# A change to a kernel

A Trainium2 kernel in raw Bass. Each change is traced through the code before it is run; then its result is given, and at the end why.

## The inputs

From the reference program:

~~~python
D_MODEL = 2048
BATCH = 1
SEQ = 256
DEPTH = 1
EPS = 1e-6
BLOCK = 128
NEG_INF = -1e30
MLA_HEADS = 8
MLA_NOPE = 128
MLA_ROPE = 64
MLA_V = 128
MLA_Q_RANK = 512
MLA_KV_RANK = 256
MLA_QK = MLA_NOPE + MLA_ROPE
ROPE_THETA = 10000.0
SWA_HEADS = 16
SWA_KV_HEADS = 2
SWA_HD = 64
SWA_GROUP = SWA_HEADS // SWA_KV_HEADS
WINDOW = 128
N_BUCKETS = 32
MAX_DISTANCE = 128
PEER_HEADS = 8
PEER_NKEYS = 128
PEER_N = PEER_NKEYS * PEER_NKEYS
PEER_DQ = 256
PEER_TOPK = 16
PEER_CHUNK = 64
MLA_OUT = MLA_HEADS * MLA_V
SWA_OUT = SWA_HEADS * SWA_HD
MIX_WIDTH = MLA_OUT + SWA_OUT
IN_SPLITS = (MLA_Q_RANK, MLA_KV_RANK, MLA_ROPE, SWA_HEADS * SWA_HD, SWA_KV_HEADS * SWA_HD, SWA_KV_HEADS * SWA_HD)
IN_COLS = sum(IN_SPLITS)
GRID_W = 64
DA_HEADS = 4
DA_HEAD_DIM = 128
DA_WIDTH = DA_HEADS * 2 * DA_HEAD_DIM
Q_BLOCK = 128
NA_HEADS = 8
NA_HEAD_DIM = 128
NA_WIDTH = NA_HEADS * NA_HEAD_DIM
NA_KH_MAX = 8
NA_KW = 16
D_FF = 4 * D_MODEL
N_BRANCHES = 2
IN_COLS_2 = sum(IN_SPLITS_2)
def setup_inputs(seed=0):
    out = dict(first_inputs(seed))
    for name, value in second_inputs(seed + 1).items():
        if name != "x":
            out[name + "_2"] = value
    return out
def setup_inputs(seed=0):
    import zlib
    import numpy as np
    out = dict(_drawn_inputs(seed))
    spreads = {}
    factors = {'swa_sinks': 2.759, 'lam_k1_2': 64.0, 'na_rpb_2': 4.796, 'lam_k2_2': 3.724}
    for name, (base, spread) in spreads.items():
        noise = np.random.default_rng([zlib.crc32(name.encode()), seed]).standard_normal(out[name].shape)
        drawn = base * np.exp(spread * noise) if base else spread * noise
        out[name] = __import__('jax').numpy.asarray(drawn.astype(out[name].dtype))
    for name, factor in factors.items():
        out[name] = (out[name] * factor).astype(out[name].dtype)
    return out
~~~

## The kernel

This version passes the check below. Parts that the changes do not touch are left out, as marked.

~~~python
import numpy as np
NPIECE = 1024
def threshold_rows():
    import math
    thr = [float(b) for b in range(17)]
    for j in range(1, 16):
        thr.append(float(math.ceil(16.0 * 8.0 ** (j / 16.0) - 1e-9)))
    thr[0] = -3.0e38
    return np.array(thr, np.float32)
def constants():
    p = np.arange(128)
    c = np.zeros((128, 882), np.float32)
# ... lines 13 to 30 left out
def build(nc, D, out):
# ... lines 32 to 40 left out
    with ExitStack() as ctx:
# ... lines 42 to 56 left out
        Y = sb("Y", [128, 2, 2048])
# ... lines 58 to 66 left out
        PS = ctx.enter_context(nc.psum_tensor("PS", [128, 8, 512], f32))
# ... lines 68 to 73 left out
        Yf = Y[:, :, :].rearrange("p t n -> p (t n)")
# ... lines 75 to 86 left out
        OH = [Y[:, i, 1024:2048].rearrange("p (k q) -> p k q", k=8) for i in range(2)]
# ... lines 88 to 92 left out
        qlat, qtmp = Y[:, :, 0:512], Y[:, :, 512:1024]
# ... lines 94 to 96 left out
        OM, OS = Y[:, :, 0:1024], Y[:, :, 1024:2048]
        ps3 = [M[:, 10240 + 512 * i:10752 + 512 * i] for i in range(3)]
        VM = row2(0, 2048, Rf)
        SC = Y[:, :, :].rearrange("p t (h n) -> p t h n", h=16)
# ... lines 101 to 136 left out
        order = []
        def plan(name, first, n):
            order.extend((name, i) for i in range(first, first + n))
# ... lines 140 to 174 left out
        def walk(steps):
            count, latest, passed = {}, {}, {}
            def go(step, *a):
                if step in steps:
                    steps[step](*a)
            def up(engine, name):
                count[name] = count.get(name, 0) + 1
                latest[engine] = (sem(name), count[name])
                return latest[engine]
# ... lines 184 to 194 left out
            def fresh(engine, *toks):
                need = {}
                for s, v in flat(toks):
                    if v > max(passed.get((engine, s.name), 0), need.get(s.name, (s, 0))[1]):
                        need[s.name] = (s, v)
                for name, (s, v) in need.items():
                    passed[engine, name] = v
                return list(need.values())
# ... lines 203 to 205 left out
            def stat(n):
                a = n_st[0]
                n_st[0] += n
                assert n_st[0] <= NST, n_st
                return ST[:, a:a + n]
# ... lines 211 to 244 left out
                        active.append(units.pop(0))
                    for g in list(active):
                        if next(g, 1) == 1:
                            active.remove(g)
                    yield
            accs = Slots([0, 1])
            misc = Slots([4, 5, 6, 7])
            PT = Slots([0, 1])
            halves = Slots([TMP[:, 0:512], TMP[:, 512:1024]])
            def lend_banks():
                for _ in range(2):
                    pair, free = take(accs)
                    misc.give(2 * pair, free)
                    misc.give(2 * pair + 1, free)
            def return_banks():
                free = {b: f for b, f in misc.free}
                assert len(free) == 8
                misc.free[:] = [(b, f) for b, f in misc.free if b >= 4]
                for pair in range(2):
                    accs.give(pair, free[2 * pair], free[2 * pair + 1])
            at, n_split, n_load = [0], [0], [0]
            def ensure_split(i):
                while n_split[0] <= min(i, len(order) - 1):
                    n = n_split[0]
                    while n_load[0] <= min(n + NR - 1, len(order) - 1):
                        go("load_piece", n_load[0])
                        n_load[0] += 1
                    go("split", n)
                    up("ACT", "hi_split")
                    up("DVE", "lo_split")
                    n_split[0] += 1
            def piece(name, k, ahead=NH - 1):
                n = at[0]
                assert order[n] == (name, k), (order[n], name, k)
                ensure_split(n + ahead)
                at[0] += 1
                return n, fresh("PE", (s_lo, n + 1))
            def used_up():
                last = up("PE", "piece_used")
                if at[0] < len(order):
                    ensure_split(at[0] + NH - 2)
                return last
            def gemm(name, first, kts, lh, ll, ltok, step_idle=1, hold=0, mid=False, lead=LEAD):
                pair, free = take(accs)
                b = [banks[2 * pair], banks[2 * pair + 1]]
                n = kts // 2
                for c in range(n):
                    while len(ltok) < (min(c + lead, n) if c >= hold else c + 1):
                        step(0)
                    i, low = piece(name, first + c)
                    high = fresh("PE", (s_hi, i + 1))
                    if mid:
                        go("mm", i, b, c, n, lh, ll, high, low, fresh("PE", ltok[c], free), (0,))
                        step(step_idle)
                        go("mm", i, b, c, n, lh, ll, [], [], [], (1,))
                    else:
                        go("mm", i, b, c, n, lh, ll, high, low, fresh("PE", ltok[c], free))
                    last = used_up()
                    if c < n - 1:
                        step(step_idle)
                return pair, b, last
            def gemm_rows(name, first, kts, lh, ll, ltok, after):
                pair, free = take(accs)
                b = [banks[2 * pair], banks[2 * pair + 1]]
                n = kts // 2
                for c in range(n - 3):
                    while len(ltok) < min(c + LEAD, n):
                        step(0)
                    i, low = piece(name, first + c)
                    go("mm", i, b, c, n, lh, ll, fresh("PE", (s_hi, i + 1)), low, fresh("PE", ltok[c], free))
                    used_up()
                    step()
                while len(ltok) < n:
                    step(0)
                held = [(piece(name, first + c, n - 1 - c), c) for c in range(n - 3, n)]
                for t in range(2):
                    go("mm_rows", [(i, c, split if t == 0 else []) for (i, split), c in held], t, b, n, lh, ll,
                       fresh("PE", ltok, free))
                    if t == 0:
                        last = up("PE", "rows_done")
# ... lines 325 to 332 stand in the diff
                taken = [take(accs) for _ in units]
                for c in range(4):
                    while len(toks) < min(2 * c + lead, 8):
                        step(0)
                    for n, (u, (pair, free)) in enumerate(zip(units, taken)):
                        i, low = piece(name, 4 * u + c)
                        high = fresh("PE", (s_hi, i + 1))
                        b = [banks[2 * pair], banks[2 * pair + 1]]
                        go("mm_wide", i, b, c, both, high, low, fresh("PE", toks[2 * c:2 * c + 2], free))
                        last = used_up()
                        if c == 3:
                            post(u, pair, last)
                        elif n < len(units):
                            step()
            def transposed(srcs, bank, *toks):
                go("transpose", srcs, bank, fresh("PE", toks))
                return up("PE", "transposed")
            def trans_split(src, kts, hi, lo, gcol, toks, free, done, pause=True):
                for k0 in range(0, kts, 2):
                    bank, bfree = yield from wait_for(misc)
                    tk = transposed([src(k0 + i, t) for i in range(2) for t in range(2)], bank, toks, bfree)
                    if pause:
                        yield
                    g = None if gcol is None else [gcol(k0), gcol(k0 + 1)]
                    wa = fresh("ACT", tk, free)
                    th = up("ACT", "x_hi")
                    wv = fresh("DVE", th, free)
                    go("x_split", bank, hi(k0, 2), lo(k0, 2), g, wa, wv)
                    low = up("DVE", "x_lo")
                    misc.give(bank, low)
                    done.append(low)
                    yield
            def norm_stat(ssp, F, toks):
                ss, r = stat(2), stat(2)
                go("norm_stat", ssp, ss, F, r, fresh("DVE", toks))
                return r, up("DVE", "root")
            def norm_part(ssp, F, toks):
                s, part = stat(2), stat(2)
                go("norm_part", ssp, s, part, F, fresh("DVE", toks))
                return part, up("DVE", "norm_part")
            def norm_row(ss, F, r, part, toks):
                go("norm_row", ss, F, r, part, fresh("DVE", toks))
                return up("DVE", "row_root")
            def late_stat(ssp, F, toks, delay):
                ss, r, box = stat(2), stat(2), []
                def later():
                    for _ in range(delay):
                        yield
                    go("norm_stat", ssp, ss, F, r, fresh("DVE", toks))
                    box.append(up("DVE", "root"))
                tasks.append(later())
                return r, box
            def late_squares(src, junk, F, toks, delay):
                ss, r, box = stat(2), stat(2), []
                def later():
                    for _ in range(delay):
                        yield
                    wa, ta = fresh("ACT", toks), up("ACT", "row_square")
                    go("row_squares", src(0), src(1), junk(0), junk(1), ss, F, r, wa, fresh("DVE", toks), fresh("DVE", ta))
                    box.append(up("DVE", "root"))
                tasks.append(later())
                return r, box
            def turned_rows(ready, hi, lo, g0, free, done):
                for j in range(4):
                    while len(ready) <= j:
                        yield
                    yield from trans_split(lambda kt, t: R[:, t, 512 * j + 128 * kt:512 * j + 128 * kt + 128], 4,
                                           lambda kt, m: hi(4 * j + kt, m), lambda kt, m: lo(4 * j + kt, m),
                                           lambda kt: GC[:, g0 + 4 * j + kt:g0 + 4 * j + kt + 1], ready[j], free, done)
            def head_norm(x, U, L, mul, toks, box):
                while len(halves.free) < 2:
                    yield
                t1 = [f for _, f in halves.free]
                halves.free.clear()
                tmp = TMP[:, 0:2 * U * L].rearrange("p (t u l) -> p t u l", t=2, u=U)
                go("head_square", tmp, x, fresh("ACT", toks, t1))
                ta = up("ACT", "head_square")
                yield
                ss, r = stat(2 * U), stat(2 * U)
                go("head_sum", tmp, U, ss, fresh("DVE", ta))
# ... lines 413 to 431 left out
            def attend(scores, U, nk, scale, sink, pslots, blocks, pv, finish, combine=None, per_head=None, added=None, slack=0):
# ... lines 433 to 435 left out
                m, nm, sm, ri = stat(U), stat(U), stat(U), stat(U)
# ... lines 437 to 451 left out
                if sink is not None:
                    es, ee = stat(U), stat(U)
# ... lines 454 to 457 left out
                if combine is not None:
                    go("row_inv", sm, ee, ri, fresh("DVE", te, t4))
                    tr = up("DVE", "row_inv")
                    te = combine(ps, ri, [te, tr])
# ... lines 462 to 481 left out
                if combine is None:
                    go("row_inv", sm, ee, ri, fresh("DVE", t_exp, t4))
                    tr = up("DVE", "row_inv")
                yield
                misc.give(bank, finish(bank, ri, [tk, tr]))
# ... lines 487 to 489 left out
            BD = stat(128)
            go("prime", stat(2))
# ... lines 492 to 502 left out
            CS = stat(128).rearrange("p (c t j) -> p c t j", c=2, t=2)
            t_rope, t_steps = [], []
            def rope_angles():
# ... lines 506 to 508 left out
                go("angles", stat(2), fresh("DVE", t_pos, t_freq, [f for _, f in free]))
# ... lines 510 to 520 left out
            ssx = stat(8).rearrange("p (t c) -> p t c", t=2)
# ... lines 522 to 530 left out
            ss_x, rx, t_rx = stat(2), stat(2), []
# ... lines 532 to 577 left out
            ensure_split(0)
# ... lines 579 to 681 left out
            rq, rk = stat(16).rearrange("p (t h) -> p t h", t=2), stat(16).rearrange("p (t h) -> p t h", t=2)
            ssq, ssk = stat(32).rearrange("p (a t h) -> p a t h", a=2, t=2), stat(16).rearrange("p (t h) -> p t h", t=2)
            sspe = stat(2)
# ... lines 685 to 701 left out
            def q_rope(ts, te, j):
                tr = []
                for t in range(2):
# ... lines 705 to 710 left out
                    tr.append(rope(ts[:, t, :].rearrange("p (u c h) -> p u c h", u=8, c=2), 8, 32, CS[:, 0, t], CS[:, 1, t],
                                   [a, t_rope, x_read], Y[:, 0, 1024:2048]))
# ... lines 713 to 715 left out
                yield from trans_split(lambda kt, t: ts[:, t, 128 * kt:128 * kt + 128], 4, hl(AH, 8), hl(AL, 8),
                                       None, tr, a_free, qt_done)
# ... lines 718 to 723 left out
            def k_nope(ts, te, j):
                h = slice(4 * j, 4 * j + 4)
# ... lines 726 to 745 left out
            def k_rope():
# ... lines 747 to 749 left out
                for t in range(2):
                    go("gain_row", kpe[:, t, :], gk, fresh("DVE", t_kpe, t_gr, t_rk, latest["ACT"]))
                    w = up("DVE", "gained")
                    a.append(rope(kpe[:, t, :].rearrange("p (u c h) -> p u c h", u=1, c=2), 1, 32, CS[:, 0, t], CS[:, 1, t],
                                  [w, t_rope, x_read], Y[:, 0, 1024:2048]))
                    yield
                for d, hi, lo, free_d in ((1, odd(BH), odd(BL), kv_free), (0, hl(AH, 12), hl(AL, 12), a_free)):
# ... lines 757 to 760 left out
                    tr = up("DVE", "kpe_spread")
# ... lines 762 to 764 left out
                    yield from trans_split(lambda kt, t: ts[:, t, 128 * kt:128 * kt + 128], 4, hi, lo, None, tr, free_d,
# ... lines 766 to 849 left out
            everything = everyone()
            go("reload_x", fresh("POOL", everything))
# ... lines 852 to 857 left out
            def row_factor(x, toks, delay=0):
                ss, r, box = stat(2), stat(2), []
                def later():
                    for _ in range(delay):
                        yield
                    for t in range(2):
                        go("group_squares", x, t, ss, fresh("ACT", toks, everything, latest["ACT"]))
# ... lines 865 to 871 left out
            psw = Slots(ps3, everything)
# ... lines 873 to 876 left out
            t_R = [t_x]
            ssr = stat(8).rearrange("p (t c) -> p t c", t=2)
# ... lines 879 to 897 left out
            everything = everyone()
            r_os, t_os = row_factor(OS, list(os_done.values()))
            nP, r_ready = [], []
            tasks.append(turned_rows(r_ready, hl(BH), hl(BL), 38, everything, nP))
            for j in range(4):
# ... lines 903 to 908 left out
                t_R += [a, up("ACT", "residual_square")]
                r_ready.append(a)
            mixed_read = last
            r2, t_r2 = late_stat(ssr, 2048, t_R, 3)
            everything = everyone()
            nB, t_sc = [], [[], []]
            def sub_scores(c):
                i, split = piece("sub_keys", c)
                for q4 in range(2):
                    for t in range(2):
# ... lines 919 to 923 left out
                        go("sub_out", c, q4, t, bank, r2, fresh("ACT", tk, t_r2, everything))
# ... lines 925 to 949 left out
            def routing():
                tasks.append(scatter())
                for g in range(2):
                    for t in range(2):
                        while len(t_sc[g]) < 4:
                            yield
                        hs = slice(4 * g, 4 * g + 4)
                        for hp in range(8 * g, 8 * g + 8):
                            go("top16", SC[:, t, hp, :], V16[:, t, hp, :], I16u[:, t, hp, :], fresh("DVE", t_sc[g], everything))
# ... lines 959 to 972 left out
                        sm, ri = stat(4), stat(4)
# ... lines 974 to 996 left out
            q_slots = Slots(range(2), everything)
# ... lines 998 to 1015 left out
            def row_of_r2(start=everything):
# ... lines 1017 to 1028 left out
            gel_slots = Slots(range(4), everything)
# ... lines 1030 to 1086 left out
            lastR = t_R
            peer_read = latest["PE"]
            nA, r_ready = [], []
            for sc in range(16):
# ... lines 1091 to 1095 left out
                for j in range(4):
                    pair, b, last = gemm("peer_v", 16 * sc + 4 * j, 8, AH[:, o:o + 8, :], AL[:, o:o + 8, :], wB[sc])
                    out_r = add_residual(b, last, j, lastR, sc == 15)
                    accs.give(pair, out_r[0])
                    if sc == 15:
                        t_R = t_R + out_r
                        r_ready.append(out_r[0])
                lastR = [latest["DVE"]]
# ... lines 1104 to 1106 left out
            r3, t_r3 = late_stat(ssr, 2048, t_R, 4)
            everything = everyone()
            rows = Slots([M[:, 8192 + 1024 * i:9216 + 1024 * i].rearrange("p (t n) -> p t n", t=2) for i in range(2)],
                         everything)
            pslots = Slots([M[:, 10240 + 512 * i:10752 + 512 * i] for i in range(2)], everything)
            go("load_lam", fresh("POOL", everything))
            t_l = landing("lam_landed")
            ls, le, lam = stat(2), stat(2), stat(1)
            t_lam = []
            def lam_sum(start=everything):
# ... lines 1117 to 1128 left out
            def qk_post(pair, b, last, name, dst, j, turn, mul):
                ts, free = take(rows)
                te = evac2(pair, b, last, lambda t: ts[:, t, :], free, t_r3, r=r3)
                def later():
# ... lines 1133 to 1142 left out
                    for k0 in (0, 2):
# ... lines 1144 to 1147 left out
                        go("cols", dst[:, 4 * j + k0:4 * j + k0 + 2, :], bank, mul, fresh("ACT", tk, everything))
# ... lines 1149 to 1153 left out
            def da_unit(h, t):
# ... lines 1155 to 1157 left out
                def combine(ps, ri, toks):
                    go("da_combine", ps, ri, stat(1), lam, fresh("DVE", toks, t_lam))
# ... lines 1160 to 1169 left out
            def nb_fetch(h):
                go("na_bias", h, fresh("POOL", nb_free.get(h - 2, everything)))
# ... lines 1172 to 1200 left out
            def heads_normed():
                tt = []
                for t in range(2):
                    s8, s4, r = stat(8), stat(4), stat(4)
# ... lines 1205 to 1216 left out
                yield from trans_split(lambda kt, t: QA[:, kt, 128 * t:128 * t + 128], 8, hl(AH, 0), hl(AL, 0),
                                       lambda kt: GC[:, 86 + kt % 2:87 + kt % 2], tt, everything, nBa)
            def branch_b():
                yield from pipelined([na_unit(h) for h in range(8)], 2)
                yield from trans_split(lambda kt, t: QN[:, kt, 128 * t:128 * t + 128], 8, hl(AH, 8), hl(AL, 8),
                                       None, on_done, everything, nBb)
            nb_fetch(0)
            nb_fetch(1)
            for n, (name, dst, rp_, mul) in enumerate((("QA", QA, True, 1.0), ("KA", KA, True, 1.0), ("VA", VA, None, 1.0),
                                                       ("QN", QN, False, 128 ** -0.5), ("KN", KN, False, 1.0),
                                                       ("VN", VN, None, 1.0))):
                for j in range(2):
                    pair, b, last = gemm("w_in_2", 16 * n + 8 * j, 16, BH, BL, nA)
                    if rp_ is None:
                        tdone[name] += evac2(pair, b, last, lambda t: dst[:, t, 512 * j:512 * j + 512], everything, t_r3, r=r3)
                    else:
                        qk_post(pair, b, last, name, dst, j, rp_, mul)
                if name == "VA":
                    finish_tasks()
                    idle.append(branch_a())
            while not da_over:
                step()
            a_over = da_over[0]
            idle.append(branch_b())
            t_gate = {}
            for j in range(8):
                pair, b, last = gemm("w_in_2", 96 + 8 * j, 16, BH, BL, nA)
                if j == 4:
                    finish_idle()
                    b_over = everyone()
                go("gate_sigmoid", j, b, r3, fresh("ACT", last, t_r3, a_over if j < 4 else b_over))
                t_gate[j] = up("ACT", "gate_sigmoid")
                accs.give(pair, t_gate[j])
            nC = []
            gates_read = last
            def mixed(j, tok):
                yield
                yield from trans_split(lambda kt, t: gate[j][:, t, 128 * kt:128 * kt + 128], 4, hl(BH, 4 * j), hl(BL, 4 * j),
                                       None, tok, gates_read, nC)
            for j in range(4):
                pair, b, last = gemm("w_branch_a", 4 * j, 8, AH[:, 0:8, :], AL[:, 0:8, :], nBa)
                go("gated", j, b, fresh("DVE", last, t_gate[j]))
                ta = up("DVE", "gated")
                accs.give(pair, ta)
                pair, b, last = gemm("w_branch_b", 4 * j, 8, AH[:, 8:16, :], AL[:, 8:16, :], nBb)
                go("gated", 4 + j, b, fresh("DVE", last, t_gate[4 + j]))
                tb = up("DVE", "gated")
                accs.give(pair, tb)
                go("gate_sum", j, fresh("DVE", ta, tb))
                tasks.append(mixed(j, up("DVE", "gate_sum")))
            branch_read = last
            everything = everyone()
            go("load_post", "post_mix", fresh("POOL", everything))
            t_gw = landing("post_landed")
            n_sq = [0]
            t_sq = []
            def square(x, acc, toks, scale=1.0):
                wa = fresh("ACT", toks, latest["ACT"])
                go("junk_square", junks[n_sq[0] % 4], x, acc, scale, wa)
                n_sq[0] += 1
                return up("ACT", "junk_square")
            def weigh(j, ty, t_gw, ssy):
                c = slice(512 * j, 512 * j + 512)
                for t in range(2):
                    a = square(Y[:, t, c], ssy[:, t, j:j + 1], [ty, everything, t_r4], r4[:, t:t + 1])
                    t_sq.append(a)
                    go("scaled_gain", Y[:, t, c], Y[:, t, c], c, r4[:, t:t + 1], fresh("DVE", a, t_gw))
                    a = up("DVE", "post_gain")
                return a
            def mix_residual(r, tr, toks, lastR, ready, done):
                turned = []
                def split(j):
                    for k0, bank, tk in turned[j]:
                        g = [GC[:, 70 + k0 + i:71 + k0 + i] for i in range(2)]
                        wa = fresh("ACT", tk, branch_read)
                        th = up("ACT", "x_hi")
                        wv = fresh("DVE", th, branch_read)
                        go("x_split", bank, AH[:, k0:k0 + 2, :], AL[:, k0:k0 + 2, :], g, wa, wv)
                        done.append(up("DVE", "x_lo"))
                        misc.give(bank, done[-1])
# ... lines 1297 to 1304 stand in the diff
                        bank, bfree = yield from wait_for(misc)
                        tk = transposed([R[:, t, 128 * (k0 + i):128 * (k0 + i) + 128] for i in range(2) for t in range(2)],
                                        bank, a, bfree)
                        turned[-1].append((k0, bank, tk))
                    if j == 0:
                        ensure_split(at[0] + 1)
                    else:
                        yield
                    split(j)
                    yield
            def mlp_squares(ready, turned):
                while len(turned) < 8:
                    yield
                for j in range(4):
                    for t in range(2):
                        t_R.append(square(R[:, t, 512 * j:512 * j + 512], ssr[:, t, j:j + 1], ready[j]))
                    yield
                go("norm_stat", ssr, ss4, 2048, r4, fresh("DVE", t_R))
                a = up("DVE", "root")
                yield
# ... lines 1325 to 1340 stand in the diff
                    pair, b, last = gemm("w_out_2", 8 * j, 16, BH, BL, nC)
                    for t in range(2):
                        weighed_rows(j)(t, b, last)
                else:
                    part, t_part = norm_part(ssy[:, :, 0:3], 2048, t_sq)
                    pair, b, last = gemm_rows("w_out_2", 8 * j, 16, BH, BL, nC, weighed_rows(j))
                accs.give(pair, t_gain[-2:], t_sq[-2:])
            nA, r_ready = [], []
            everything = everyone()
            finish_tasks()
            tasks.append(mix_residual(r_mix, row_ends, t_gain, t_R, r_ready, nA))
            up_free = everything
            t_R = []
            go("load_post", "post_mlp", fresh("POOL", everything))
            t_gw = landing("post_landed")
            z_slots = Slots(range(4), everything)
            wB, vdone = {s: [] for s in range(8)}, {}
            ss4, r4, t_r4 = stat(2), stat(2), []
            tasks.append(mlp_squares(r_ready, nA))
            def up_post(u, pair, last):
                zi, zfree = take(z_slots)
                go("up_low", zi, pair, fresh("ACT", last, zfree))
                tl = up("ACT", "up_low")
                go("up_sum", zi, pair, fresh("DVE", tl))
                ta = up("DVE", "up_sum")
                accs.give(pair, ta)
                s, k = u // 4, 2 * (u % 8)
                def later():
                    yield
                    go("relu_square", zi, fresh("DVE", ta))
                    a = up("DVE", "relu_square")
                    yield
                    free = [up_free, vdone.get(s - 2)]
                    go("square_hi", zi, k, fresh("ACT", a, free))
                    th = up("ACT", "square_hi")
                    go("square_lo", zi, k, fresh("DVE", th, free))
                    wB[s].append(up("DVE", "square_lo"))
                    z_slots.give(zi, wB[s][-1])
                tasks.append(later())
            def up_proj(s):
                groups = [[0, 1], [2], [3]] if s == 0 else [[4 * s + q] for q in range(4)]
                for units in groups:
                    gemm_wide("w_up", units, AA, nA, up_post)
            ty, stored, r_end = {}, [], stat(2)
            def store(j, t, a):
                go("store", j, t, fresh("SP", a))
                stored.append(landing(f"out_stored{2 * j + t}"))
            def end_rows(t, b, last):
                c = slice(1536, 2048)
                go("down_row", b, t, c, fresh("DVE", last, ty[3]))
                a = up("DVE", "down_add")
                s = square(Y[:, t, c], ssy[:, t, 3:4], [a, everything], r4[:, t:t + 1])
                go("scaled_gain", ends[:, t, c], Y[:, t, c], c, r4[:, t:t + 1], fresh("DVE", a, t_gw, y_free))
                g = up("DVE", "post_gain")
                if t == 1:
                    add_rows(0, (2, 3), [rows_end[0], gained[0]])
                rows_end.append(norm_row(ssy[:, t, 3:4], 2048, r_end[:, t:t + 1], part[:, t:t + 1], [s, t_part]))
                gained.append(g)
                if t == 0:
                    add_rows(0, (0, 1), [rows_end[0], gained[0]])
                else:
                    add_rows(1, range(4), [rows_end[1], gained[1]])
            def add_rows(t, chunks, toks):
                for j in chunks:
                    go("post_add", t, slice(512 * j, 512 * j + 512), r_end, ends if j == 3 else Y,
                       fresh("DVE", toks, t_R, [ty[i] for i in range(3)]))
                    store(j, t, up("DVE", "post_add"))
            ends = M[:, 0:4096].rearrange("p (t n) -> p t n", t=2)
            rows_end, gained = [], []
            for s in range(9):
                if s < 8:
                    up_proj(s)
                if s == 0:
                    y_free = everyone()
                    continue
                d = s - 1
                o = 8 * (d % 2)
                for j in range(4):
                    if d == 7 and j == 3:
                        part, t_part = norm_part(ssy[:, :, 0:3], 2048, t_sq[-6:])
# ... lines 1421 to 1423 left out
                    c = slice(512 * j, 512 * j + 512)
                    if d == 0:
                        ty[j] = evac2(pair, b, last, lambda t: Y[:, t, c], y_free)
# ... lines 1427 to 1430 left out
                    if d == 7:
                        ty[j] = weigh(j, ty[j], t_gw, ssy)
                vdone[d] = [last]
            finish_idle()
            assert at[0] == len(order)
            go("end", fresh("SP", stored, g_written, list(a_written.values())))
        def tensor_program(e):
# ... lines 1438 to 1442 left out
            def gemm_piece(i, b, c, n, lh, ll, high, low, free, kks=(0, 1)):
# ... lines 1444 to 1448 left out
                for kk in kks:
                    kt = 2 * c + kk
                    w = slice(512 * kk, 512 * kk + 512)
                    for t in range(2):
                        a = slice(128 * t, 128 * t + 128)
# ... lines 1454 to 1459 left out
                for kk in kks:
                    kt = 2 * c + kk
                    w = slice(512 * kk, 512 * kk + 512)
                    for t in range(2):
                        a = slice(128 * t, 128 * t + 128)
# ... lines 1465 to 1467 left out
            def gemm_rows(held, t, b, n, lh, ll, free):
                for mark in free:
                    e.wait_ge(*mark)
                a = slice(128 * t, 128 * t + 128)
                for i, c, split in held:
# ... lines 1473 to 1475 left out
                    for kk in range(2):
                        kt = 2 * c + kk
                        w = slice(512 * kk, 512 * kk + 512)
# ... lines 1479 to 1486 left out
            def wide_piece(i, b, c, both, high, low, free):
# ... lines 1488 to 1492 left out
                for kk in range(4):
                    kt = 4 * c + kk
                    x = both[:, kt, :, :].rearrange("p a n -> p (a n)")
                    for m in range(2):
                        w = slice(256 * kk + 128 * m, 256 * kk + 128 * m + 128)
# ... lines 1498 to 1501 left out
                for kk in range(4):
                    kt = 4 * c + kk
                    for m in range(2):
                        w = slice(256 * kk + 128 * m, 256 * kk + 128 * m + 128)
# ... lines 1506 to 1519 left out
            def kpe_mm(i, bank, split, free):
# ... lines 1521 to 1526 left out
                for kt in range(16):
                    w = slice(64 * kt, 64 * kt + 64)
# ... lines 1529 to 1557 left out
            def mla_scores(bank, t, h0, U, nk, ready):
                for mark in ready:
                    e.wait_ge(*mark)
                a = slice(128 * t, 128 * t + 128)
# ... lines 1562 to 1582 left out
            def sub_scores(i, c, q4, t, bank, end, split, ready):
# ... lines 1584 to 1588 left out
                for m in range(4):
                    hp = 8 * c + 4 * q4 + m
                    w = slice(128 * (4 * q4 + m), 128 * (4 * q4 + m) + 128)
                    a = slice(128 * t, 128 * t + 128)
# ... lines 1593 to 1632 left out
        def scalar_program(e):
# ... lines 1634 to 1647 left out
            def x_square(j, ssx, landed, _):
                c = slice(512 * j, 512 * j + 512)
                for mark in landed:
                    e.wait_ge(*mark)
                act(Y[:, 0, c], R[:, 0, c], ACT.Square, "x_square_a", accum_out=ssx[:, 0, j:j + 1])
# ... lines 1653 to 1721 left out
            def residual_square(j, ssr, ready):
                c = slice(512 * j, 512 * j + 512)
                for mark in ready:
                    e.wait_ge(*mark)
                e.activation(Y[:, 0, c], R[:, 0, c], ACT.Square, accum_out=ssr[:, 0, j:j + 1])
                act(Y[:, 1, c], R[:, 1, c], ACT.Square, "residual_square", accum_out=ssr[:, 1, j:j + 1])
# ... lines 1728 to 1803 left out
        def vector_program(e):
# ... lines 1805 to 1840 left out
            def x_square(j, ssx, _, landed):
                c = slice(512 * j, 512 * j + 512)
                for mark in landed:
                    e.wait_ge(*mark)
                e.tensor_tensor_reduce(out=Y[:, 1, c], in0=R[:, 1, c], in1=R[:, 1, c], scale=1.0, scalar=0.0, op0=ALU.mult,
# ... lines 1846 to 2065 left out
            def residual(b, j, ready):
                c = slice(512 * j, 512 * j + 512)
# ... lines 2068 to 2072 left out
            def scaled_residual(b, j, r, ready):
                c = slice(512 * j, 512 * j + 512)
# ... lines 2075 to 2089 left out
            def q_lo(u, qi, ready):
                for mark in ready:
                    e.wait_ge(*mark)
                k = slice(2 * u, 2 * u + 2)
# ... lines 2094 to 2133 left out
            def rank_halves(hs, ready):
                for mark in ready:
                    e.wait_ge(*mark)
                s = slice(16 * hs.start, 16 * hs.stop)
# ... lines 2138 to 2161 left out
            def expert_ids(t, hs, ready):
                for mark in ready:
                    e.wait_ge(*mark)
                s = slice(16 * hs.start, 16 * hs.stop)
# ... lines 2166 to 2271 left out
                last.then_inc(sem("gate_sum"), 1)
# ... lines 2273 to 2275 left out
                e.tensor_tensor(o, x, grow[:, c], ALU.mult).then_inc(sem("post_gain"), 1)
            def post_add(t, c, r, x, ready):
                for mark in ready:
                    e.wait_ge(*mark)
                e.scalar_tensor_tensor(out=R[:, t, c], in0=x[:, t, c], scalar=r[:, t:t + 1], in1=R[:, t, c], op0=ALU.mult,
                                       op1=ALU.add).then_inc(sem("post_add"), 1)
# ... lines 2282 to 2285 left out
                                       op1=ALU.mult).then_inc(sem("post_gain"), 1)
# ... lines 2287 to 2305 left out
            def down_row(b, t, c, ready):
                for mark in ready:
                    e.wait_ge(*mark)
                e.tensor_tensor(Y[:, t, c], Y[:, t, c], b[t][:, :], ALU.add).then_inc(sem("down_add"), 1)
            def down_add(b, c, ready):
                for mark in ready:
                    e.wait_ge(*mark)
                for t in range(2):
                    last = e.tensor_tensor(Y[:, t, c], Y[:, t, c], b[t][:, :], ALU.add)
                last.then_inc(sem("down_add"), 1)
            walk({"consts": consts, "split": split, "x_square": x_square, "norm_stat": norm_stat, "norm_part": norm_part, "norm_row": norm_row, "row_squares": row_squares,
# ... lines 2317 to 2327 left out
                  "down_row": down_row, "post_gain": post_gain, "post_add": post_add, "relu_square": relu_square,
# ... lines 2329 to 2385 left out
        def sync_program(e):
            def load_inputs(_):
                e.dma_start(ident, D["consts"][:, 0:128]).then_inc(sem("ident_landed"), 16)
            def load_x(j):
                c = slice(512 * j, 512 * j + 512)
# ... lines 2391 to 2393 left out
            def load_piece(m):
                name, k = order[m]
# ... lines 2396 to 2408 left out
            def store(j, t, ready):
                c = slice(512 * j, 512 * j + 512)
# ... lines 2411 to 2454 left out
    I = {k: np.asarray(v) for k, v in inputs.items()}
# ... lines 2456 to 2516 left out
~~~

## The check

Each version is built for the chip and then run in the instruction-level simulator with its race detector on. The run must end, and the outputs must be finite and agree with the reference within bounds. A version can fail by a data race, a semaphore race, a deadlock, NaN or inf, wrong values, a read of memory that it has not written, or a refusal by the build. The simulator fills memory that was never written with NaN and refuses most reads of bytes that still belong to an earlier tile. The race detector takes semaphore waits and drains, with what follows from them, as order. Queue order serves between TensorE's matmuls and transposes, except in the row-tile case below; on another engine it does not order a compute instruction's write after an earlier compute instruction's read, whatever the distance. It also counts as data races, when nothing orders them, two engines on one PSUM bank and 32-partition quadrant, reads included; two matmuls from different row tiles of one tiling mode into one bank and quadrant; and two Pool instructions in which different Q7 cores both read or both write the same 16 partitions, the cores being counted from each operand's start partition. A wait on an engine's compute instruction covers its earlier compute instructions. Most reads of SBUF or PSUM bytes last written under another tensor's name are refused, padding included.

## Change 1, to the kernel above

~~~diff
--- before.py
+++ after.py
@@ -325,8 +325,6 @@
                     else:
                         for _ in held:
                             last = up("PE", "piece_used")
-                        if at[0] < len(order):
-                            ensure_split(at[0])
                     after(t, b, last)
                 return pair, b, last
             def gemm_wide(name, units, both, toks, post, lead=2):
@@ -1297,8 +1295,10 @@
                 for j in range(4):
                     a = []
                     for t in range(2):
-                        go("post_add", t, slice(512 * j, 512 * j + 512), r, Y, fresh("DVE", tr, toks, lastR))
-                        a.append(up("DVE", "post_add"))
+                        if (t, j) not in first_added:
+                            go("post_add", t, slice(512 * j, 512 * j + 512), r, Y, fresh("DVE", tr, toks, lastR))
+                            first_added[t, j] = up("DVE", "post_add")
+                        a.append(first_added[t, j])
                     ready.append(a)
                     turned.append([])
                     for k0 in (4 * j, 4 * j + 2):
@@ -1325,16 +1325,19 @@
                 go("row_squared", r4, fresh("DVE", a))
                 t_r4.append(up("DVE", "row_squared"))
             ssy = stat(8).rearrange("p (t c) -> p t c", t=2)
-            t_gain, row_ends, r_mix = [], [], stat(2)
+            t_gain, row_ends, r_mix, first_added = [], [], stat(2), {}
             def weighed_rows(j):
                 c = slice(512 * j, 512 * j + 512)
                 def after(t, b, last):
                     go("post_gain", Y[:, t, c], b[t][:, :], c, fresh("DVE", last, t_gw, everything))
                     t_gain.append(up("DVE", "post_gain"))
-                    a = square(b[t][:, :], ssy[:, t, j:j + 1], [t_gain[-1], everything])
+                    a = square(b[t][:, :], ssy[:, t, j:j + 1], [last, everything])
                     t_sq.append(a)
                     if j == 3:
                         row_ends.append(norm_row(ssy[:, t, 3:4], 2048, r_mix[:, t:t + 1], part[:, t:t + 1], [a, t_part]))
+                        if t == 0:
+                            go("post_add", 0, slice(0, 512), r_mix, Y, fresh("DVE", row_ends[-1], t_gain, t_R))
+                            first_added[0, 0] = up("DVE", "post_add")
                 return after
             for j in range(4):
                 if j < 3:
~~~

### Trace

1. The hunks in diff order.
 - `gemm_rows`, `t == 1` arm: removes `if at[0] < len(order): ensure_split(at[0])`. It touches piece loads and splits, and the `hi_split`/`lo_split` counts.
 - `mix_residual`: `post_add` is issued only for a `(t, j)` not in `first_added`; otherwise the stored token is used. It touches R, Y and semaphore `post_add`.
 - The declaration gains the dictionary `first_added`.
 - `weighed_rows.after`: the tokens of `square` change from `[t_gain[-1], everything]` to `[last, everything]`. It touches PSUM banks `b[t]`, read by ACT and DVE.
 - `weighed_rows.after`, `j == 3`, `t == 0`: a new `post_add` on row half 0, columns 0 to 511.

2. The removed split. Does anything else issue the splits it issued? `piece` calls `ensure_split(n + ahead)` before it uses piece n, and `mix_residual` at `j == 0` calls `ensure_split(at[0] + 1)`. `ensure_split` is idempotent through `n_split[0]`, and every engine program replays the same walk, so token numbers such as `(s_lo, n + 1)` still name the same split. The three `up("PE", "piece_used")` calls remain. The splits only come later in ACT's and DVE's streams. No wait is lost here, because `piece` itself gives the `s_lo` token and `gemm` gives the `s_hi` token.

3. The new `post_add`, call by call. The `gemm_rows` call with `j == 3` runs `after(0, ...)` and then `after(1, ...)`. At `after(0)`, `t_gain` holds 6 tokens from j = 0, 1, 2 and one from (3, 0), 7 in all. `row_ends` holds one, the `row_root` token that follows the write of `r_mix[:, 0:1]`. The instruction reads `Y[:, 0, 0:512]`, `r_mix[:, 0:1]` and `R[:, 0, 0:512]`, and writes the same R columns.
 - Y: written by `post_gain` at j = 0, t = 0; `t_gain` covers it, since a wait on a later increment of that semaphore covers the earlier ones.
 - `r_mix[:, 0:1]`: covered by `row_ends[-1]`. The other column is not read, because the scalar is `r[:, t:t + 1]` with t = 0.
 - R: last touched by the residual adds in `t_R`. At this call `t_R` is still the old list, as `t_R = []` stands after the loop. Earlier readers of R on PE are behind `everything`, which DVE already waited for in `post_gain`.
 All operands are SBUF tensors on VectorE in the form used elsewhere. This closes.

4. The skip in `mix_residual`. At j = 0, t = 0 the key `(0, 0)` exists, so `a` gets the stored token. For t = 1 and for j = 1 to 3 the seven other adds are issued. Eight adds in total, each R chunk once: no double add. The transposes wait on `a`, which holds `[first_added[0, 0], first_added[1, 0]]` at j = 0, so PE reads R after the adds. `ready[0]` also holds both tokens for `mlp_squares`. The stored token is an ordinary `(sem, count)` pair, and `fresh` compares it by value. This closes too.

5. The altered wait of `square`. First trip, j = 0: `gemm("w_out_2", 0, 16, ...)` takes a pair and returns `b = [banks[2 * pair], banks[2 * pair + 1]]` and `last`, PE's `piece_used` token. `weighed_rows(0)(0, b, last)` issues on DVE `go("post_gain", Y[:, t, c], b[t][:, :], c, fresh("DVE", last, t_gw, everything))`. Its source `b[0]` is one whole 512-column fp32 row per partition, that is one 2 KiB bank on all four quadrants. The same function then issues on ACT `junk_square` with `x = b[t][:, :]`, reading the same bank on the same partitions.

6. Question: is there still an order between the two reads of `b[0]`? `square` builds `wa = fresh("ACT", toks, latest["ACT"])`. Before, `toks` held `t_gain[-1]`, the `post_gain` token just raised, so ACT started after DVE had finished with the bank. Now `toks` is `[last, everything]`. `last` is PE's increment, `everything` was taken before this loop, and `latest["ACT"]` is ACT's own last token. None follows this `post_gain`. In the other direction, DVE's `post_gain` waits for `last`, `t_gw` (the landing of the gain row) and `everything`; none comes from this `square`. Both engines can begin once the matmul group is done.

7. Could an indirect token order them? DVE's preceding instruction does not matter, since the square would have to wait on DVE's result or the reverse. A split's ACT-to-DVE wait lying between them is not issued inside `after`: `go` of `post_gain`, `up`, then `square` follow directly. So no such chain exists between this pair. The added ACT wait on its own earlier instruction gives nothing about DVE.

8. Second half and later trips. For t = 1 the pair is `banks[2 * pair + 1]`, with the same waits: `post_gain` on DVE after `last`, `junk_square` on ACT after `last`. For j = 1, 2 the same repeats, and for j = 3 `last` is the rows token. Eight pairs in all are unordered. The release `accs.give(pair, t_gain[-2:], t_sq[-2:])` waits for both engines, so the next matmul into the bank is safe; it says nothing between the two readers.

9. What the rule says about two reads. The Trainium skill's PSUM page states that ScalarE and VectorE on one bank and 32-partition quadrant at once raise `PSUM_COLLISION`, reads against reads included, and that colliding readers mostly get wrong data. The check's race detector counts that pair as a data race, reads included. Distinct destinations (Y for DVE, a junk buffer for ACT) do not help, since the shared resource is the bank.

10. Weighing. The removed split, the new `post_add` and the `first_added` skip close by the lines quoted. The unordered pair at j = 0, t = 0 is met first and holds on every schedule, since no wait connects it. Forecast: a data race report for the PSUM bank of `b[0]`, between VectorE's `post_gain` and ScalarE's `junk_square`.

Verdict before the run: it fails with a data race (chance of passing: 3 in 100).

### Result

The version failed with a data race.

~~~text
PsumBankConflict: PSUM bank conflict (core 0): DVE READ(PS) and the earlier Activation READ(PS) both use PSUM bank 0, partitions 0-31, and nothing orders them: the earlier instruction is Activation instruction #1421 and engine DVE is only synchronized with Activation instructions through #1420.
Prior Instruction I-7920 : ACT Activation wait:S[gate_sum]>=4 out=[dt.float32@M_set+10240:[[12288, 128], [1, 512]], dt.float32@ST_set+919:[[1080, 128], [1, 1]]] in=[dt.float32@PS_set:[[4096, 128], [1, 512]], 0, 1, 0] func=ActivationFunctionType.Square  update:S[junk_square]++1
Current Instruction I-14515 : DVE TensorTensor wait:S[gate_sum]>=4 out=[dt.float32@Y_set:[[4096, 128], [1, 512]]] in=[dt.float32@PS_set:[[4096, 128], [1, 512]], dt.float32@M_set+8192:[[12288, 128], [1, 512]]] op=AluOpType.mult  update:S[post_gain]++1
~~~

## Trying a fix

Step 6 found it: I-7920, the ACT Square, and I-14515, DVE's `post_gain` multiply, both read PSUM bank 0 behind only `gate_sum` >= 4, so DVE stands at ACT #1420, not #1421. A repair must order them; restoring `t_gain[-1]` does so for all eight pairs.

~~~diff
--- before.py
+++ after.py
@@ -1332,5 +1332,5 @@
                     go("post_gain", Y[:, t, c], b[t][:, :], c, fresh("DVE", last, t_gw, everything))
                     t_gain.append(up("DVE", "post_gain"))
-                    a = square(b[t][:, :], ssy[:, t, j:j + 1], [last, everything])
+                    a = square(b[t][:, :], ssy[:, t, j:j + 1], [t_gain[-1], everything])
                     t_sq.append(a)
                     if j == 3:
~~~

Each square waits for the `post_gain` just issued on its bank, so DVE's read ends before ACT's begins, and the token also implies PE's `last`. No cycle arises: `post_gain` stands before the early `post_add` in DVE's stream. The early add and the later splits stay and now run to the end for the first time; a left-out user of R or of a piece slot is the remaining risk, and a small one. Chance of passing: 93 in 100.

The patched version passed the check.

The run confirms that the restored token cures the fault: each square is ordered after the `post_gain` on its bank, and the version passes; the patched version was not run on a chip. The patch gives up the overlap of the two reads of one bank, which was one part of the change. The early `post_add`, the `first_added` skip and the removed split stay, and passed together, not each alone. The words "behind only `gate_sum` >= 4" above are too narrow: by the code both instructions also wait for PE's `last`, and `post_gain` for `t_gw`; none of these waits orders the two reads.

## Why change 1 failed

The rule that decides the case is that of the check and of the Trainium skill's PSUM page: accesses of two engines to one bank and 32-partition quadrant must be ordered, reads included. Before the change, `t_gain[-1]` in the tokens of `square` protected the pair.

A chip would be harmed where the two reads overlap: the skill page reports `PSUM_COLLISION`, status 1004, and mostly wrong data for colliding readers. This kernel on a chip: not run.

The trace in hindsight. The forecast was right. Step 6 decided it by comparing the tokens left in `square` with those of `post_gain`.

Step 8 has one slip: at j = 3 `last` is the `rows_done` token for t = 0, while the `t == 1` arm of `gemm_rows` sets it to a `piece_used` token. Both are PE increments, so the count of eight unordered pairs stands. Step 2 names `gemm` for the `s_hi` token; the next pieces after the change, those of `w_up`, go through `gemm_wide`, which takes that token as well.

Steps 2, 3 and 4 closed the removed split, the early `post_add` and the `first_added` skip. The patched version keeps all three and passes, which settles those doubts for the check. Step 3's statement that `t_R` holds the residual adds rests partly on left-out lines, as does step 2's on the split instructions.

To carry over. When a change drops or swaps a wait token on an instruction that accesses PSUM, check whether the dropped token was the sole order against another engine's access to the same bank and quadrant; two reads there conflict as well.
